# A change to a kernel

A Trainium2 kernel in raw Bass for eight cores. Each change is traced through the code before it is run; then its result is given, and at the end why.

## The inputs

From the reference program:

~~~python
D_MODEL = 1024
BATCH = 16
SEQ = 2048
DEPTH = 2
A_HEADS = 8
A_NOPE = 64
A_ROPE = 32
A_V = 64
A_Q_LORA = 256
A_KV_LORA = 128
ROPE_THETA = 10000.0
Q_BLOCK = 128
B_HEADS = 8
B_HEAD_DIM = 64
B_GROUPS = ((128, 1), (512, 4), (2048, 16))
C_HEADS = 8
C_KV_HEADS = 2
C_HEAD_DIM = 64
C_RADIUS = 128
N_BUCKETS = 32
MAX_DISTANCE = 1024
D_FF_DENSE = 2816
N_EXPERTS = 8
TOP_K = 2
D_FF_EXPERT = 3584
N_BRANCH = 3
EPS = 1e-6
NEG_INF = -1e30
A_COLS = A_Q_LORA + A_KV_LORA + A_ROPE
B_COLS = 3 * B_HEADS * B_HEAD_DIM
C_COLS = (C_HEADS + 2 * C_KV_HEADS) * C_HEAD_DIM
G_COLS = N_BRANCH * D_MODEL
IN_COLS = A_COLS + B_COLS + C_COLS + G_COLS
kernel_name = 'hybrid_gated_mla_dilated_swa_moe_encoder'
def setup_inputs(seed: int = 0) -> dict:
    key = jax.random.key(seed)
    ks = iter(jax.random.split(key, 32))
    n_dense = (DEPTH + 1) // 2
    n_moe = DEPTH // 2
    L = DEPTH
    def nrm(shape, scale):
        return jax.random.normal(next(ks), shape, jnp.float32) * scale
    def gain(shape):
        return 1.0 + nrm(shape, 0.05)
    return {
        'x': nrm((BATCH, SEQ, D_MODEL), 1.0),
        'norm1_g': gain((L, D_MODEL)),
        'w_in': nrm((L, D_MODEL, IN_COLS), D_MODEL ** -0.5),
        'q_norm_g': gain((L, A_Q_LORA)),
        'w_uq': nrm((L, A_Q_LORA, A_HEADS * (A_NOPE + A_ROPE)), A_Q_LORA ** -0.5),
        'kv_norm_g': gain((L, A_KV_LORA)),
        'w_ukv': nrm((L, A_KV_LORA, A_HEADS * (A_NOPE + A_V)), A_KV_LORA ** -0.5),
        'sink_logit': nrm((L, C_HEADS), 0.5),
        'rel_bias': nrm((N_BUCKETS, B_HEADS + C_HEADS), 0.5),
        'w_branch_a': nrm((L, A_HEADS * A_V, D_MODEL), (A_HEADS * A_V) ** -0.5),
        'w_branch_b': nrm((L, B_HEADS * B_HEAD_DIM, D_MODEL), (B_HEADS * B_HEAD_DIM) ** -0.5),
        'w_branch_c': nrm((L, C_HEADS * C_HEAD_DIM, D_MODEL), (C_HEADS * C_HEAD_DIM) ** -0.5),
        'w_out': nrm((L, D_MODEL, D_MODEL), D_MODEL ** -0.5),
        'norm2_g': gain((L, D_MODEL)),
        'ffn_w_gate': nrm((n_dense, D_MODEL, D_FF_DENSE), D_MODEL ** -0.5),
        'ffn_w_up': nrm((n_dense, D_MODEL, D_FF_DENSE), D_MODEL ** -0.5),
        'ffn_w_down': nrm((n_dense, D_FF_DENSE, D_MODEL), D_FF_DENSE ** -0.5),
        'router_w': nrm((n_moe, D_MODEL, N_EXPERTS), D_MODEL ** -0.5),
        'exp_w_gate': nrm((n_moe, N_EXPERTS, D_MODEL, D_FF_EXPERT), D_MODEL ** -0.5),
        'exp_w_up': nrm((n_moe, N_EXPERTS, D_MODEL, D_FF_EXPERT), D_MODEL ** -0.5),
        'exp_w_down': nrm((n_moe, N_EXPERTS, D_FF_EXPERT, D_MODEL), D_FF_EXPERT ** -0.5),
        'final_g': gain((D_MODEL,)),
    }
~~~

## The kernel

This version passes the check below. Parts that the changes do not touch are left out, as marked.

~~~python
import math
from contextlib import ExitStack
import numpy as np
import concourse.bass as bass
import concourse.mybir as mybir
from concourse.bass_utils import run_bass_kernel_spmd
F32 = mybir.dt.float32
BF16 = mybir.dt.bfloat16
I32 = mybir.dt.int32
AF = mybir.ActivationFunctionType
ALU = mybir.AluOpType
AX = mybir.AxisListType
S = 2048
D = 1024
KC = 8
NT = 4
TW = 512
NL = 2
A_COLS = 416
B0 = 416
C0 = 1952
G0 = 2720
IN_COLS = 5792
DFF = 2816
NE = 8
DFE = 3584
GW = 2048
EPS = 1e-6
NCORES = 8
NSEQ = 2
ENGS = ["pe", "act", "dve", "pool", "sp"]
SEM_ROLL = 24000
ARENA_GROUPS = ("Y", "A")
NG = DFE // 512
NTOK = NSEQ * S
BLK = 512
NBLK = NTOK * 2 // BLK + NE - 1
NPAD = NBLK - NTOK * 2 // BLK
TROWS = NE * NTOK + NPAD * BLK
XROWS = NTOK + BLK
RC_W8, RC_I, RC_B, RC_EO, RC_GP, RC_P = 0, 8, 16, 40, 48, 56
EVAC = "dve"
class Slot:
    def __init__(self, prog, name):
        self.sem = prog._new_sem("s_" + name)
        self.count = 0
class Prog:
# ... lines 48 to 61 left out
    def _new_sem(self, name):
        s = self.stack.enter_context(self.nc.semaphore(name))
        self.sems.append(s)
        return len(self.sems) - 1
# ... lines 66 to 85 left out
        for tok, kind in deps:
# ... lines 87 to 96 left out
    def _update(self, tok, reads, writes):
# ... lines 98 to 108 left out
        for k in writes:
            self.state[k] = [tok, []]
    def do_fence(self, groups):
        best = {}
        for g in groups:
            for t in self.fence.get(g, ()):
                if t[0] not in best or best[t[0]][1] < t[1]:
                    best[t[0]] = t
        dead = [k for k in self.state if k[0] in groups]
        for k in dead:
            st = self.state.pop(k)
            toks = list(st[1])
            if st[0] is not None:
                toks.append(st[0])
            for t in toks:
                if t[0] not in best or best[t[0]][1] < t[1]:
                    best[t[0]] = t
        for g in groups:
            self.fence[g] = list(best.values())
    def op(self, eng, fn, reads=(), writes=()):
        waits = self._deps(eng, reads, writes)
        if self.eng_cnt[eng] >= SEM_ROLL:
            self.nroll += 1
            self.eng_sem[eng] = self._new_sem("e_%s_%d" % (eng, self.nroll))
            self.eng_cnt[eng] = 0
        self.eng_cnt[eng] += 1
        tok = (self.eng_sem[eng], self.eng_cnt[eng], eng, False)
        self.ops[eng].append((fn, waits, self.eng_sem[eng], 1))
        self._update(tok, reads, writes)
    def dma(self, eng, fn, slot, reads=(), writes=()):
        waits = self._deps(eng, reads, writes)
        slot.count += 16
        tok = (slot.sem, slot.count, eng, True)
        self.ops[eng].append((fn, waits, slot.sem, 16))
        self._update(tok, reads, writes)
    def wait_all(self, eng, keys):
        waits = self._deps(eng, keys, ())
        self.ops[eng].append((None, waits, None, 0))
# ... lines 147 to 151 left out
            def run(e, lst):
                for fn, waits, semid, inc in lst:
                    for (sid, val) in waits:
                        e.wait_ge(sems[sid], val)
                    if fn is None:
                        continue
                    fn(e).then_inc(sems[semid], inc)
            @block.tensor
            def _(e):
                run(e, ops["pe"])
            @block.scalar
            def _(e):
                run(e, ops["act"])
            @block.vector
            def _(e):
                run(e, ops["dve"])
            @block.gpsimd
            def _(e):
                run(e, ops["pool"])
            @block.sync
            def _(e):
                run(e, ops["sp"])
def _t5_bucket(rel):
    nb = 16
    max_exact = 8
    ret = np.where(rel > 0, nb, 0)
    n = np.abs(rel)
    nf = np.maximum(n, 1).astype(np.float32)
    large = max_exact + (np.log(nf / np.float32(max_exact)) / np.float32(math.log(1024 / max_exact))
                         * np.float32(nb - max_exact)).astype(np.int32)
    large = np.minimum(large, nb - 1)
    return ret + np.where(n < max_exact, n, large)
def _const_tables():
    half = 16
# ... lines 186 to 196 left out
    mult = np.zeros((16, 4, 512), np.float32)
# ... lines 198 to 201 left out
    mult = mult.reshape(16, GW)
    ident = np.eye(128, dtype=np.float32)
    return rope, oh, mult, ident
def build(nseq=NSEQ, dbg=None, stop=99, do_tables=True, xp=0, flags=()):
    nc = bass.Bass("TRN2", target_bir_lowering=False)
    def din(name, shape, dt=F32):
        return nc.dram_tensor(name, list(shape), dt, kind="ExternalInput").ap()
# ... lines 209 to 223 left out
    c_tri_d = din("c_tri", [128, 128])
    c_tok_d = din("c_tok", [128, NTOK // 128], I32)
    c_tab_d = din("c_tab", [TROWS // 4, 8], I32)
    c_gbc_d = din("c_gbc", [2, 128, D])
    gains_d = din("gains", [128, 40])
    qg_d = din("qg", [128, 4])
    kvg_d = din("kvg", [128, 2])
    sinkb_d = din("sinkb", [128, 16])
    c_rope_d = din("c_rope", [128, S])
    c_oh_d = din("c_oh", [32, GW])
    c_mult_d = din("c_mult", [16, GW])
    c_ident_d = din("c_ident", [128, 128])
    out_d = nc.dram_tensor("out", [nseq, S, D], F32, kind="ExternalOutput").ap()
    ebf_d = [nc.dram_tensor("ebf%d" % i, [NE * NG * 128, 4096], BF16, kind="Internal").ap() for i in range(3)]
    tab_d = nc.dram_tensor("tab", [TROWS // 4, 8], I32, kind="Internal").ap()
    tab_rows = bass.AP(tab_d.tensor, 0, [[2, TROWS], [1, 2]])
    xres_d = nc.dram_tensor("xres", [XROWS, D], F32, kind="Internal").ap()
    h2_d = nc.dram_tensor("h2", [XROWS, D], BF16, kind="Internal").ap()
    out_flat = bass.AP(out_d.tensor, 0, [[D, nseq * S], [1, D]])
    gtab_d = nc.dram_tensor("gtab", [16, GW], BF16, kind="Internal").ap()
    tabb_d = nc.dram_tensor("tabb", [128, 8 * 640], BF16, kind="Internal").ap()
    tabc_d = nc.dram_tensor("tabc", [128, 8 * 384], BF16, kind="Internal").ap()
    vb_d = nc.dram_tensor("vb", [S, 768], BF16, kind="Internal").ap()
    dbg_d = None
    if dbg is not None:
        dbg_d = nc.dram_tensor("dbg", [128, 12 * S], BF16, kind="ExternalOutput").ap()
    with ExitStack() as st:
        P = Prog(nc, st)
        def sb(name, shape, dt):
            return st.enter_context(nc.sbuf_tensor(name, list(shape), dt))
        xT = sb("xT", [128, KC, S], F32)
        hT = sb("hT", [128, KC, S], BF16)
        arena = sb("arena", [128, 49152], BF16)
        wx = sb("wx", [128, 7168], BF16)
        ident = sb("ident", [128, 128], F32)
        onesb = sb("onesb", [128, 128], BF16)
        cst = sb("cst", [128, 8], F32)
        csum = sb("csum", [128, 8], F32)
        gains = sb("gains_sb", [128, 40], F32)
# ... lines 263 to 265 left out
        psall = st.enter_context(nc.psum_tensor("ps", [128, 4096], F32))
        ps = [psall[:, i * 512:(i + 1) * 512] for i in range(8)]
        def cv(off, n, dt=BF16):
            if dt == BF16:
                return arena[:, off:off + n]
            return arena[:, off:off + 2 * n].bitcast(F32)
        slots = {}
        def slot(name):
            if name not in slots:
                slots[name] = Slot(P, name)
            return slots[name]
        PSK = [("PS", i) for i in range(8)]
        def mm(out, lhsT, rhs, start, stop, reads, writes):
            P.op("pe", lambda e: e.matmul(out, lhsT=lhsT, rhs=rhs, start=start, stop=stop), reads, writes)
        def tr(out, in_, reads, writes):
            P.op("pe", lambda e: e.transpose(out, in_, ident[:]), reads, writes)
        def act(out, in_, func, reads, writes, scale=None, bias=None, accum=None):
            kw = {}
            if accum is not None:
                kw["accum_out"] = accum
            if scale is not None:
                kw["scale"] = scale
            if bias is not None:
                kw["bias"] = bias
            P.op("act", lambda e: e.activation(out=out, in_=in_, func=func, **kw), reads, writes)
        def cp(eng, out, in_, reads, writes):
            if eng == "act":
                P.op("act", lambda e: e.activation(out=out, in_=in_, func=AF.Copy), reads, writes)
            else:
                P.op(eng, lambda e: e.tensor_copy(out=out, in_=in_), reads, writes)
        def tt(out, in0, in1, op, reads, writes, eng="dve"):
            P.op(eng, lambda e: e.tensor_tensor(out=out, in0=in0, in1=in1, op=op), reads, writes)
        def ts(out, in0, s1, op0, reads, writes, s2=None, op1=None, eng="dve"):
            if op1 is None:
                P.op(eng, lambda e: e.tensor_scalar(out=out, in0=in0, scalar1=s1, scalar2=None, op0=op0), reads, writes)
            else:
                P.op(eng, lambda e: e.tensor_scalar(out=out, in0=in0, scalar1=s1, scalar2=s2, op0=op0, op1=op1),
                     reads, writes)
        def stt(out, in0, scalar, in1, op0, op1, reads, writes):
            P.op("dve", lambda e: e.scalar_tensor_tensor(out=out, in0=in0, scalar=scalar, in1=in1, op0=op0, op1=op1),
                 reads, writes)
        def recip(out, in_, reads, writes):
            P.op("dve", lambda e: e.reciprocal(out=out, in_=in_), reads, writes)
        def memset(eng, ap, val, writes):
            P.op(eng, lambda e: e.memset(ap, val), (), writes)
        def dma(eng, out, in_, sl, reads, writes):
            P.dma(eng, lambda e: e.dma_start(out=out, in_=in_), sl, reads, writes)
        def gather(out, src, idx, sl, reads, writes):
            P.dma("pool", lambda e: e.indirect_dma_start(out=out, out_offset=None, in_=src,
                                                         in_offset=bass.IndirectOffsetOnAxis(ap=idx, axis=0)), sl, reads, writes)
        def scatter(dst, idx, in_, sl, reads, writes, add):
            kw = dict(compute_op=ALU.add) if add else {}
            P.dma("pool", lambda e: e.indirect_dma_start(out=dst, out_offset=bass.IndirectOffsetOnAxis(ap=idx, axis=0),
                                                         in_=in_, in_offset=None, **kw), sl, reads, writes)
        exp_src = [exp_wg_d, exp_wu_d, exp_wd_d]
        precast_todo = [(w, e * NG + g) for e in range(NE) for g in range(NG) for w in range(3)]
        def precast(n):
            for _ in range(n):
                if precast_todo:
                    w, r = precast_todo.pop(0)
                    src = exp_src[w][r * 128:(r + 1) * 128, :].rearrange("p (a c) -> (p a) c", c=2048)
                    dst = ebf_d[w][r * 128:(r + 1) * 128, :].rearrange("p (a c) -> (p a) c", c=2048)
                    dma("pool", dst, src, slot("pre"), [], [("D", "ebf", w, r)])
        def fence():
            P.do_fence(ARENA_GROUPS)
# ... lines 331 to 380 left out
        U = 24576
# ... lines 382 to 385 left out
        SB = [0, 1, 2, 7]
        rd = cv(U + 13824, 512, F32)
        dtmp = cv(U + 14848, 512, F32)
        R = U + 15872
        TOP = 40960
# ... lines 391 to 393 left out
        RT = TOP + 6144
        def rmsnorm_tile(t, gcol, out_fn, out_keys_fn, nbank):
            tsl = slice(t * TW, (t + 1) * TW)
            xk = [("X", kc, t) for kc in range(KC)]
            act(sq, xT[:, :, tsl], AF.Square, xk, [("A", "sq")])
            for kc in range(KC):
                mm(ps[nbank][:, :], onesb[:], sq[:, kc, :], kc == 0, kc == KC - 1,
                   [("A", "sq"), ("C", "onesb")], [PSK[nbank]])
            act(sd, ps[nbank][:, :], AF.Sqrt, [PSK[nbank], ("C", "cst")], [("A", "sd")], scale=1.0 / D, bias=cst[:, 0:1])
            recip(rstd, sd, [("A", "sd")], [("A", "rstd")])
            for kc in range(KC):
                stt(out_fn(kc), xT[:, kc, tsl], gains[:, gcol + kc:gcol + kc + 1], rstd, ALU.mult, ALU.mult,
                    [("X", kc, t), ("A", "rstd"), ("C", "gains")], out_keys_fn(kc))
        def norm_to_h(gcol):
            for t in range(NT):
                tsl = slice(t * TW, (t + 1) * TW)
                rmsnorm_tile(t, gcol, lambda kc: hT[:, kc, tsl], lambda kc: [("H", kc, t)], 2 + (t % 2))
        def attention(Q, K, V, scale, h, qkeys, kkeys, vkey, ychunk0, fillers=()):
# ... lines 412 to 415 left out
            DEPTH = 3
# ... lines 417 to 426 left out
            def finalize(qt):
                qsl = slice(qt * TW, (qt + 1) * TW)
                ob = 3 + (qt % 2)
                recip(rd[nr, :], ps[ob][dr, :], [PSK[ob]], [("A", "rd")])
                tt(yT[nr, chunk, qsl], ps[ob][nr, :], rd[nr, :], ALU.mult, [PSK[ob], ("A", "rd")],
                   [("Y", chunk, qt, parity)])
            def pv_one():
                pb_, pkb, pqt, first, last = queue.pop(0)
                ob = 3 + (pqt % 2)
                mm(ps[ob][:, :], V[:, pkb, :], Pt[pb_], first, last, [("A", "Pt", pb_), vkey], [PSK[ob]])
                if last:
                    finalize(pqt)
# ... lines 439 to 456 left out
        def mixer_a(l):
# ... lines 458 to 525 left out
            def proj_chunks(h):
# ... lines 527 to 529 left out
                def mk_t(t):
                    def f():
                        tsl = slice(t * TW, (t + 1) * TW)
                        for kc in range(2):
                            mm(ps[5][:, :], Wq[:, kc, h, :], qnT[:, kc, tsl], kc == 0, kc == 1,
                               [("A", "Wq"), ("Y", "qnT", kc, t)], [PSK[5]])
                        tt(Qb[hb][:, tsl], ps[5][:, :], rope[:, tsl], ALU.mult, [PSK[5], ("Y", "rope")], [("A", "Q", hb, t)])
                        mm(ps[5][0:64, :], Wkv[:, h * 128:h * 128 + 64], kvnT[:, tsl], True, True,
                           [("A", "Wkv"), ("Y", "kvnT", t)], [PSK[5]])
                        cp(EVAC, Kb[hb][0:64, tsl], ps[5][0:64, :], [PSK[5]], [("A", "K", hb, t)])
                    return f
                def mk_v(half):
                    def f():
                        bank = 6
                        pv = ps[bank][:, :].rearrange("p (b c) -> p b c", b=8)
                        for j in range(8):
                            tb = half * 8 + j
                            mm(pv[:, j, :], kvnT[:, tb * 128:(tb + 1) * 128], Wkv[:, h * 128 + 64:h * 128 + 128], True, True,
                               [("A", "Wkv"), ("Y", "kvnT", tb // 4)], [PSK[bank]])
                        cp(EVAC, Vb[hb][:, half * 8:half * 8 + 8, voff:voff + 64], pv, [PSK[bank]], [("A", "V", hb)])
                    return f
# ... lines 551 to 563 left out
        def mixer_b(l):
# ... lines 565 to 576 left out
            def load_pair(pp):
                i = pp % 2
                for w in range(2):
                    c0 = B0 + w * 512 + pp * 128
                    dma("pool", Wqk[i][:, :, w * 128:(w + 1) * 128], win[:, :, c0:c0 + 128], slot("Wqk%d_%d" % (i, w)), [], [("W", "Wqk", i, w)])
                dma("sp", tabs[i].rearrange("p h c -> p (h c)"), tabb_d[:, pp * 1280:(pp + 1) * 1280], slot("tabl%d" % i), [("D", "tabb")], [("Y", "tabs", i)])
            def load_v(pp):
                i = pp % 2
                for r in range(4):
                    for o in range(3):
                        if o == 0:
                            src = bass.AP(vb_d.tensor, r * 512 * 768 + pp * 192, [[768, 128], [128 * 768, 4], [1, 192]])
                        elif o == 1:
                            src = bass.AP(vb_d.tensor, r * 768 + pp * 192, [[4 * 768, 128], [512 * 768, 4], [1, 192]])
                        else:
                            src = bass.AP(vb_d.tensor, r * 768 + pp * 192, [[16 * 768, 128], [4 * 768, 4], [1, 192]])
                        dma("sp", Vp[i][:, o, r * 4:r * 4 + 4, :], src, slot("Vp%d_%d_%d" % (i, o, r)), vbk, [("A", "Vp", i, o, r)])
# ... lines 594 to 596 left out
                def mk(w, t):
                    def f():
                        tsl = slice(t * TW, (t + 1) * TW)
                        for kc in range(KC):
                            mm(ps[7][:, :], Wqk[i][:, kc, w * 128:(w + 1) * 128], hT[:, kc, tsl], kc == 0, kc == KC - 1,
                               [("W", "Wqk", i, w), ("H", kc, t)], [PSK[7]])
                        if w == 0:
                            dst = Qp[i][:, 64:2112].rearrange("p (r a) -> p r a", r=4)[:, :, t * 128:(t + 1) * 128]
                            cp("dve", dst, ps[7].rearrange("p (a r) -> p r a", r=4), [PSK[7]], [("A", "Q", i, t)])
                        else:
                            cp("dve", Kp[i][:, tsl], ps[7], [PSK[7]], [("A", "K", i, t)])
                    return f
# ... lines 609 to 612 left out
            def head_steps(h):
# ... lines 614 to 617 left out
                Q, K, V = Qp[i], Kp[i], Vp[i]
# ... lines 619 to 655 left out
            def finalize(h):
                nr = slice(64 * (h % 2), 64 * (h % 2) + 64)
                dr = slice(64 - 64 * (h % 2), 128 - 64 * (h % 2))
                chunk = 4 + h // 2
                for r in range(4):
                    rd_ = rdb[r % 2]
                    act(rd_[nr, :], ps[r][dr, :], AF.Ln, [PSK[r]], [("W", "rdb", r % 2)])
                    act(rd_[nr, :], rd_[nr, :], AF.Exp, [("W", "rdb", r % 2)], [("W", "rdb", r % 2)], scale=-1.0)
                    tt(yT[nr, chunk, r::4], ps[r][nr, :], rd_[nr, :], ALU.mult, [PSK[r], ("W", "rdb", r % 2)],
                       [("Y", chunk, r, h % 2)])
            queue = []
            def pv_one():
                h, b, pv, last = queue.pop(0)
                i = (h // 2) % 2
                for n_, (o, v, r, oc, pc, first) in enumerate(pv):
                    mm(ps[r][:, oc], v, Pb[b][:, pc], first, last and n_ >= len(pv) - 4,
                       [("A", "Pb", b)] + [("A", "Vp", i, o, x) for x in range(4)], [PSK[r]])
                if last:
                    finalize(h)
# ... lines 675 to 724 left out
            def load_q(q):
                for w in range(2):
                    c0 = C0 + (q + 4 * w) * 64
                    dma("pool", Wq[q % 2][:, :, w * 64:(w + 1) * 64], win[:, :, c0:c0 + 64], slot("Wcq%d_%d" % (q % 2, w)), [], [("A", "Wcq", q % 2, w)])
            def proj_q(q):
                i = q % 2
                def mk(t):
                    def f():
                        for kc in range(KC):
                            mm(ps[7][:, :], Wq[i][:, kc, :], hT[:, kc, t * TW:(t + 1) * TW], kc == 0, kc == KC - 1,
                               [("A", "Wcq", i, 0), ("A", "Wcq", i, 1), ("H", kc, t)], [PSK[7]])
                        cp("dve", Qc[i][:, 128 + t * TW:128 + (t + 1) * TW], ps[7][:, :], [PSK[7]], [("A", "Q", i, t)])
                    return f
                return [mk(t) for t in range(NT)]
            def mk_k(t):
                for kc in range(KC):
                    mm(ps[6][:, :], Wkv[:, kc, 0:128], hT[:, kc, t * TW:(t + 1) * TW], kc == 0, kc == KC - 1,
                       [("A", "Wkvc"), ("H", kc, t)], [PSK[6]])
                cp("act", Kc[:, t * TW:(t + 1) * TW], ps[6][:, :], [PSK[6]], [("A", "K", t)])
            def mk_v(b4):
                bank = 4 + b4 % 2
                for j in range(4):
                    tb = 4 * b4 + j
                    for kc in range(KC):
                        mm(ps[bank][:, j * 128:(j + 1) * 128], hT[:, kc, tb * 128:(tb + 1) * 128], Wkv[:, kc, 128:256], kc == 0, kc == KC - 1,
                           [("A", "Wkvc"), ("H", kc, b4)], [PSK[bank]])
                cp("act", Vc[:, b4 * 4:b4 * 4 + 4, :].rearrange("p b (x c) -> p b x c", x=3)[:, :, 0::2, :],
                   ps[bank].rearrange("p (b w c) -> p b w c", b=4, w=2), [PSK[bank]], [("A", "V", b4)])
# ... lines 753 to 758 left out
            def finalize(h, t, bank, n):
                nr = slice(64 * (h % 2), 64 * (h % 2) + 64)
                ni = slice(64 * (h // 4), 64 * (h // 4) + 64)
                di = slice(64 - 64 * (h // 4), 128 - 64 * (h // 4))
                chunk = 8 + h // 2
                col = l * 8 + h
                rd_ = rdc[n % 2]
                rk = ("A", "rdc", n % 2)
                act(rd_[ni, :], ps[bank][di, :], AF.Ln, [PSK[bank], ("C", "esink")], [rk], bias=esink[di, col:col + 1])
                act(rd_[ni, :], rd_[ni, :], AF.Exp, [rk], [rk], scale=-1.0)
                tt(yT[nr, chunk, t * TW:(t + 1) * TW], ps[bank][ni, :], rd_[ni, :], ALU.mult, [PSK[bank], rk], [("Y", chunk, t, h % 2)])
# ... lines 770 to 885 left out
        def ffn_groups(wg_ap, wu_ap, wd_ap, dff, gcount):
            WG = [cv(i * 4096, 4096).rearrange("p (k c) -> p k c", k=8) for i in range(2)]
            WU = [cv(8192 + i * 4096, 4096).rearrange("p (k c) -> p k c", k=8) for i in range(2)]
            WD = [cv(16384 + i * 4096, 4096).rearrange("p (j c) -> p j c", j=4) for i in range(2)]
# ... lines 890 to 928 left out
        def ffn_dense(l):
            norm_to_h(l * 16 + 8)
            fence()
            ffn_groups(ffn_wg_d[0], ffn_wu_d[0], ffn_wd_d[0], DFF, [0])
# ... lines 933 to 938 left out
        def park(s):
# ... lines 940 to 950 left out
            m1, m2, dd, ee, d1, d2, mw = [sm[:, i, :] for i in range(7)]
            ent = [arena[:, 24240 + i * 32:24272 + i * 32].bitcast(I32).rearrange("p (j k c) -> p j k c", j=4, k=2) for i in range(4)]
            dix = [arena[:, 24400 + i * 16:24416 + i * 16].bitcast(I32).rearrange("p (k j) -> p k j", k=2) for i in range(4)]
            zrow = cv(24480, D)
            dma("sp", wrg, router_d[0].rearrange("(k p) e -> p k e", p=128), slot("wr"), [], [("A", "wr")])
            dma("sp", rtc, c_rt_d, slot("c_rt"), [], [("A", "rtc")])
            dma("sp", ctok, c_tok_d, slot("c_tok"), [], [("A", "ctok")])
            dma("sp", gbc, c_gbc_d[0], slot("gbc"), [], [("A", "gbc")])
            dma("pool", tri, c_tri_d, slot("c_tri"), [], [("A", "tri")])
            for kc in range(KC):
                ts(wrg[:, kc, :], wrg[:, kc, :], gains[:, 24 + kc:25 + kc], ALU.mult, [("A", "wr"), ("C", "gains")], [("A", "wrg", kc)])
            if s == 0:
                memset("pool", zrow, 0.0, [("A", "zrow")])
                for i in range(BLK // 128):
                    r0 = NTOK + i * 128
                    dma("sp", h2_d[r0:r0 + 128, :], zrow, slot("zrow"), [("A", "zrow")], [("D", "h2", r0 // 128)])
            def w8(n):
                return rtc[:, RC_W8:RC_W8 + 8].unsqueeze(1).broadcast_to([128, n, 8])
            def bc(ap):
                return ap.unsqueeze(2).broadcast_to([128, 4, 8])
            def first_max(src, mx, oh, skey, mkey, okey):
                P.op("dve", lambda e: e.tensor_reduce(out=mx, in_=src, axis=AX.X, op=ALU.max), [skey], [mkey])
                tt(tmp, src, bc(mx), ALU.is_equal, [skey, mkey], [("A", "rtmp")])
                tt(tmp, tmp, w8(4), ALU.mult, [("A", "rtmp"), ("A", "rtc")], [("A", "rtmp")])
                P.op("dve", lambda e: e.tensor_reduce(out=mw, in_=tmp, axis=AX.X, op=ALU.max), [("A", "rtmp")], [("A", "mw")])
                tt(oh, tmp, bc(mw), ALU.is_equal, [("A", "rtmp"), ("A", "mw")], [okey])
            for t in range(NT):
                ti = t % 2
                for j in range(4):
                    tb = t * 4 + j
                    xi = ti * 4 + j
                    tok0 = s * S + tb * 128
                    tsl = slice(tb * 128, (tb + 1) * 128)
                    for half in range(2):
                        bank = (2 * tb + half) % 4
                        pv = ps[bank][:, :].rearrange("p (k c) -> p k c", k=4)
# ... lines 987 to 1026 left out
                for j in range(4):
                    prev = csum[:] if j == 0 else Cf[:, j - 1, :]
                    pk = ("C", "csum") if j == 0 else ("A", "Cf", j - 1)
                    cp("dve", Cv[:, j, :], prev, [pk], [("A", "Cb")])
                    tt(Cf[:, j, :], prev, Mv[:, j, :], ALU.add, [pk, ("A", "Mb")], [("A", "Cf", j)])
                cp("dve", csum[:], Cf[:, 3, :], [("A", "Cf", 3)], [("C", "csum")])
                rb = 4 + ti
                mm(ps[rb][:, 0:32], tri, Mb, True, False, [("A", "tri"), ("A", "Mb")], [PSK[rb]])
                mm(ps[rb][:, 0:32], onesb[:], Cb, False, True, [("C", "onesb"), ("A", "Cb")], [PSK[rb]])
                tt(rk, ps[rb][:, 0:32].rearrange("p (j e) -> p j e", j=4),
                   rtc[:, RC_EO:RC_EO + 8].unsqueeze(1).broadcast_to([128, 4, 8]), ALU.add, [PSK[rb], ("A", "rtc")], [("A", "rk")])
                for k, (oh, ok, dk) in enumerate(((oh1, ("A", "oh1"), d1), (oh2, ("A", "oh2"), d2))):
                    tt(tmp, rk, oh, ALU.mult, [("A", "rk"), ok], [("A", "rtmp")])
                    P.op("dve", lambda e, dk=dk: e.tensor_reduce(out=dk, in_=tmp, axis=AX.X, op=ALU.add), [("A", "rtmp")], [("A", "d", k)])
                    cp("dve", dix[t][:, k, :], dk, [("A", "d", k)], [("A", "dix", t)])
                for j in range(4):
                    for k in range(2):
                        scatter(tab_rows, dix[t][:, k, j:j + 1], ent[t][:, j, k, :], slot("scat"),
                                [("A", "dix", t), ("A", "ent", t), ("D", "tab")], [("D", "tab", s, t, j, k)], False)
        def moe_blocks():
            P.do_fence(("X", "H", "Y", "A", "M"))
            dma("sp", rtc, c_rt_d, slot("c_rt"), [], [("A", "rtc")])
            cp("act", identb, ident[:], [("C", "ident")], [("A", "identb")])
            xb = xT[:].rearrange("p k s -> p (k s)").bitcast(BF16)
            hb = hT[:].rearrange("p k s -> p (k s)")
            WG = [xb[:, i * 4096:(i + 1) * 4096].rearrange("p (k c) -> p k c", k=8) for i in range(3)]
            WU = [xb[:, 12288 + i * 4096:12288 + (i + 1) * 4096].rearrange("p (k c) -> p k c", k=8) for i in range(3)]
            hgT = [xb[:, 24576 + i * 4096:24576 + (i + 1) * 4096].rearrange("p (k c) -> p k c", k=8) for i in range(2)]
            actb = hb[:, 0:14336].rearrange("p (j s) -> p j s", j=28)
            sgt = [hb[:, 14336 + i * 512:14848 + i * 512] for i in range(2)]
            WD = [cv(g * 4096, 4096).rearrange("p (j c) -> p j c", j=4) for g in range(NG)]
            hg = [cv(28672 + i * 4096, 4096).rearrange("p (j c) -> p j c", j=4) for i in range(2)]
            osb = [cv(36864 + i * 2048, D, F32) for i in range(4)]
            B = 45056
            cnt = cv(B, 8, F32)
            nbl = cv(B + 16, 8, F32)
            bend = cv(B + 32, 8, F32)
            c3 = cv(B + 48, 64, F32).rearrange("p (a b) -> p a b", a=8)
            cmp_ = cv(B + 176, NBLK * 8, F32).rearrange("p (b e) -> p b e", b=NBLK)
            eb = cv(B + 560, NBLK, F32)
            bs = cv(B + 608, NBLK, F32)
            xw = cv(B + 656, NBLK * NG, F32).rearrange("p (b g) -> p b g", b=NBLK)
            ixw = arena[:, B + 980:B + 980 + 2 * NBLK * NG].bitcast(I32).rearrange("p (b g) -> p b g", b=NBLK)
            ixt = arena[:, B + 1304:B + 1304 + 2 * NBLK].bitcast(I32)
            ent = [arena[:, B + 1360 + i * 16:B + 1376 + i * 16].bitcast(I32).rearrange("p (j c) -> p j c", j=4) for i in range(3)]
            def red(out, in_, op, reads, writes):
                P.op("dve", lambda e: e.tensor_reduce(out=out, in_=in_, axis=AX.X, op=op), reads, writes)
            cb = cv(B + 1420, 8)
            cp("dve", cb, csum[:], [("C", "csum")], [("M", "cb")])
            mm(ps[0][:, 0:8], onesb[:], cb, True, True, [("C", "onesb"), ("M", "cb")], [PSK[0]])
            cp("dve", cnt, ps[0][:, 0:8], [PSK[0]], [("M", "cnt")])
            tt(c3, cnt.unsqueeze(2).broadcast_to([128, 8, 8]), rtc[:, RC_I:RC_I + 8].unsqueeze(1).broadcast_to([128, 8, 8]),
               ALU.is_gt, [("M", "cnt"), ("A", "rtc")], [("M", "c3")])
            red(nbl, c3, ALU.add, [("M", "c3")], [("M", "nbl")])
            cp("dve", bend[:, 0:1], nbl[:, 0:1], [("M", "nbl")], [("M", "bend")])
            for e in range(1, NE):
                tt(bend[:, e:e + 1], bend[:, e - 1:e], nbl[:, e:e + 1], ALU.add, [("M", "nbl"), ("M", "bend")], [("M", "bend")])
            bio = rtc[:, RC_B:RC_B + NBLK]
            tt(cmp_, bio.unsqueeze(2).broadcast_to([128, NBLK, 8]), bend.unsqueeze(1).broadcast_to([128, NBLK, 8]), ALU.is_ge,
               [("M", "bend"), ("A", "rtc")], [("M", "cmp")])
            red(eb, cmp_, ALU.add, [("M", "cmp")], [("M", "eb")])
            tt(cmp_, cmp_, nbl.unsqueeze(1).broadcast_to([128, NBLK, 8]), ALU.mult, [("M", "cmp"), ("M", "nbl")], [("M", "cmp")])
            red(bs, cmp_, ALU.add, [("M", "cmp")], [("M", "bs")])
            tt(bs, bio, bs, ALU.subtract, [("M", "bs"), ("A", "rtc")], [("M", "bs")])
            ts(bs, bs, BLK / 4.0, ALU.mult, [("M", "bs"), ("A", "rtc")], [("M", "bs")], s2=rtc[:, RC_P:RC_P + 1], op1=ALU.add)
            stt(bs, eb, NTOK / 4.0, bs, ALU.mult, ALU.add, [("M", "eb"), ("M", "bs")], [("M", "bs")])
            cp("dve", ixt, bs, [("M", "bs")], [("M", "ixt")])
            ts(eb, eb, NE - 1.0, ALU.min, [("M", "eb")], [("M", "eb")], s2=NG * 128.0, op1=ALU.mult)
# ... lines 1095 to 1100 left out
            def load_w(T):
                b, g = divmod(T, NG)
                if b >= NBLK:
                    return
                i = T % 3
                for w, buf, nm in ((0, WG, "WG"), (1, WU, "WU")):
                    gather(buf[i].rearrange("p k c -> p (k c)"), ebf_d[w], ixw[:, b, g:g + 1], slot("%s%d" % (nm, i)),
                           [("M", "ixw"), ebk[w]], [("M", nm, i)])
            def load_d(b, g):
                gather(WD[g].rearrange("p j c -> p (j c)"), ebf_d[2], ixw[:, b, g:g + 1], slot("WD%d" % g),
                       [("M", "ixw"), ebk[2]], [("M", "WD", g)])
            def load_h(b):
                ei = b % 3
                hi = b % 2
                gather(ent[ei].rearrange("p j c -> p (j c)"), tab_d, ixt[:, b:b + 1], slot("ent%d" % ei),
                       [("M", "ixt"), ("D", "tab")] + (tabk if b == 0 else []), [("M", "ent", ei)])
                for j in range(4):
                    gather(hg[hi][:, j, :], h2_d, ent[ei][:, j, 0:1], slot("hg%d_%d" % (hi, j)),
                           [("M", "ent", ei)] + (h2k if b == 0 else []), [("M", "hg", hi, j)])
            def transp(b):
                hi = b % 2
                for kc2 in range(4):
                    bank = 4 + kc2
                    pv = ps[bank][:, :].bitcast(BF16).rearrange("p (k c) -> p k c", k=2)
                    for k2 in range(2):
                        kc = kc2 * 2 + k2
                        for j in range(4):
                            o = pv[:, k2, j * 128:(j + 1) * 128]
                            i_ = hg[hi][:, j, kc * 128:(kc + 1) * 128]
                            P.op("pe", lambda e, o=o, i_=i_: e.transpose(o, i_, identb), [("M", "hg", hi, j), ("A", "identb")], [PSK[bank]])
                    cp("act" if kc2 % 2 else "dve", hgT[hi][:, kc2 * 2:kc2 * 2 + 2, :], pv, [PSK[bank]], [("M", "hgT", hi, kc2)])
            load_h(0)
            for T in range(3):
                load_w(T)
            transp(0)
            n = 0
            osbn = 0
            for b in range(NBLK):
                hi = b % 2
                ei = b % 3
                for g in range(NG):
                    T = b * NG + g
# ... lines 1143 to 1148 left out
                               [("M", "WG", wi), ("M", "hgT", hi, kc // 2)], [PSK[gb]])
                        for kc in range(KC):
                            mm(ps[2 + gb][:, :], WU[wi][:, kc, j * 128:(j + 1) * 128], hgT[hi][:, kc, :], kc == 0, kc == KC - 1,
                               [("M", "WU", wi), ("M", "hgT", hi, kc // 2)], [PSK[2 + gb]])
                        act(sgt[gb], ps[gb][:, :], AF.Silu, [PSK[gb]], [("M", "sgt", gb)])
                        tt(actb[:, g * 4 + j, :], ps[2 + gb][:, :], sgt[gb], ALU.mult, [PSK[2 + gb], ("M", "sgt", gb)],
                           [("M", "act", g * 4 + j)])
                    load_d(b, g)
                    load_w(T + 3)
                    if g == 2 and b + 1 < NBLK:
                        load_h(b + 1)
                if b + 1 < NBLK:
                    transp(b + 1)
                for tb in range(4):
                    oi = osbn % 4
                    osbn += 1
                    for half in range(2):
                        ob = 4 + (2 * tb + half) % 4
                        for j in range(28):
                            mm(ps[ob][:, :], actb[:, j, tb * 128:(tb + 1) * 128], WD[j // 4][:, j % 4, half * 512:(half + 1) * 512],
                               j == 0, j == 27, [("M", "act", j), ("M", "WD", j // 4)], [PSK[ob]])
                        ts(osb[oi][:, half * 512:(half + 1) * 512], ps[ob][:, :], ent[ei].bitcast(F32)[:, tb, 1:2], ALU.mult,
                           [PSK[ob], ("M", "ent", ei)], [("M", "osb", oi, half)])
                    rd_ = [("M", "osb", oi, 0), ("M", "osb", oi, 1), ("M", "ent", ei)]
                    if b == 0:
                        rd_ += [("D", "xres", i) for i in range(NTOK // 128)]
                    else:
                        rd_ += [("D", "xr", b - 1, i) for i in range(4)]
                    scatter(xres_d, ent[ei][:, tb, 0:1], osb[oi], slot("add%d" % oi), rd_, [("D", "xr", b, tb)], True)
        def finish():
            P.do_fence(("X", "H", "Y", "A", "M"))
            gbc = cv(0, D, F32)
            xt = [cv(2048 + i * 2048, D, F32) for i in range(8)]
            ot = [cv(18432 + i * 2048, D, F32) for i in range(4)]
            junk = cv(26624, D)
            ss = cv(27648, 32, F32)
            dma("sp", gbc, c_gbc_d[1], slot("gbc"), [], [("A", "gbc")])
            xrk = [("D", "xr", b, i) for b in range(NBLK) for i in range(4)]
            nb = NTOK // 128
            for tb in range(nb):
                dma("sp", xt[tb % 8], xres_d[tb * 128:(tb + 1) * 128, :], slot("xt%d" % (tb % 8)), xrk if tb == 0 else [], [("A", "xt", tb % 8)])
                act(junk, xt[tb % 8], AF.Square, [("A", "xt", tb % 8)], [("A", "junk"), ("A", "ss", tb)], accum=ss[:, tb:tb + 1])
                act(ss[:, tb:tb + 1], ss[:, tb:tb + 1], AF.Sqrt, [("A", "ss", tb), ("C", "cst")], [("A", "ss", tb)], scale=1.0 / D, bias=cst[:, 0:1])
                recip(ss[:, tb:tb + 1], ss[:, tb:tb + 1], [("A", "ss", tb)], [("A", "ss", tb)])
                stt(ot[tb % 4], xt[tb % 8], ss[:, tb:tb + 1], gbc, ALU.mult, ALU.mult, [("A", "xt", tb % 8), ("A", "ss", tb), ("A", "gbc")],
                    [("A", "ot", tb % 4)])
                q = "act" if tb % 2 else "sp"
                dma(q, out_flat[tb * 128:(tb + 1) * 128, :], ot[tb % 4], slot("out%d" % (tb % 4)), [("A", "ot", tb % 4)], [("D", "out", tb)])
        for s in range(nseq):
            fence()
            xs = [cv(i * 2048, 1024, F32) for i in range(2)]
            for tb in range(16):
                bi = tb % 2
                dma("sp", xs[bi], x_d[s, tb * 128:(tb + 1) * 128, :], slot("xs%d" % bi), [], [("A", "xs", bi)])
                for half in range(2):
                    bank = (2 * tb + half) % 2
                    pv = ps[bank][:, :].rearrange("p (k c) -> p k c", k=4)
                    for k4 in range(4):
                        kc = half * 4 + k4
                        tr(pv[:, k4, :], xs[bi][:, kc * 128:(kc + 1) * 128], [("A", "xs", bi), ("C", "ident")], [PSK[bank]])
                    cp("act" if half == 0 else "dve", xT[:, half * 4:half * 4 + 4, tb * 128:(tb + 1) * 128], pv, [PSK[bank]],
                       [("X", half * 4 + k4, tb // 4) for k4 in range(4)])
            for l in range(NL):
                base = l * 10
# ... lines 1213 to 1220 left out
                if stop >= base + 3:
                    mixer_b(l)
                    fence()
                P.do_fence(("W",))
                if stop >= base + 4:
                    mixer_c(l)
# ... lines 1227 to 1231 left out
                    gate_phase(l)
                    fence()
                if stop >= base + 6:
                    if l % 2 == 0:
                        ffn_dense(l)
                    else:
                        park(s)
                    fence()
        moe_blocks()
        finish()
        final_keys = [("D", "out", tb) for tb in range(NTOK // 128)]
        if dbg is not None:
            final_keys.append(("D", "dbg"))
        P.wait_all("sp", final_keys)
        P.emit()
    return nc
class KeyList(tuple):
    pass
def _flat(keys):
    out = []
    for k in keys:
        if isinstance(k, KeyList):
            out.extend(k)
        else:
            out.append(k)
    return out
def _host_consts(inp):
    rope, oh, mult, ident = _const_tables()
# ... lines 1260 to 1282 left out
    gbc = np.stack([np.broadcast_to(np.asarray(g, np.float32)[None, :], (128, D))
                    for g in (inp["norm2_g"][1], inp["final_g"])])
    return dict(c_rt=rt, c_tri=tri, c_tok=tok, c_tab=np.ascontiguousarray(tab.reshape(TROWS // 4, 8)),
                c_gbc=np.ascontiguousarray(gbc), gains=gains, qg=qg, kvg=kvg, sinkb=sinkb, c_rope=rope, c_oh=oh, c_mult=mult, c_ident=ident)
_W_NAMES = ["w_in", "w_uq", "w_ukv", "rel_bias", "w_branch_a", "w_branch_b", "w_branch_c", "w_out",
            "ffn_w_gate", "ffn_w_up", "ffn_w_down", "router_w"]
def kernel(**inputs):
    inp = {k: np.asarray(v) for k, v in inputs.items()}
    consts = _host_consts(inp)
    shared = {k: np.ascontiguousarray(inp[k], dtype=np.float32) for k in _W_NAMES}
    shared.update(consts)
    for k in ("exp_w_gate", "exp_w_up"):
        w = np.asarray(inp[k][0], np.float32).reshape(NE, 8, 128, NG, 512)
        shared[k] = np.ascontiguousarray(w.transpose(0, 3, 2, 1, 4)).reshape(NE * NG * 128, 4096)
    w = np.asarray(inp["exp_w_down"][0], np.float32).reshape(NE, NG, 4, 128, D)
    shared["exp_w_down"] = np.ascontiguousarray(w.transpose(0, 1, 3, 2, 4)).reshape(NE * NG * 128, 4096)
    x = np.ascontiguousarray(inp["x"], dtype=np.float32)
    nc = build(NSEQ)
    in_maps = []
    for c in range(NCORES):
        m = dict(shared)
        m["x"] = x[c * NSEQ:(c + 1) * NSEQ]
        in_maps.append(m)
    res = run_bass_kernel_spmd(nc, in_maps, core_ids=list(range(NCORES)))
    out = np.concatenate([np.asarray(r["out"]) for r in res.results], axis=0)
    return out.astype(np.float32)
~~~

## The check

Each version is built for the chip and then run in the instruction-level simulator with its race detector on. The run must end, and the outputs must be finite and agree with the reference within bounds. A version can fail by a data race, a semaphore race, a deadlock, NaN or inf, wrong values, a read of memory that it has not written, or a refusal by the build. The simulator fills memory that was never written with NaN and refuses most reads of bytes that still belong to an earlier tile.

## Change 1, to the kernel above

~~~diff
--- before.py
+++ after.py
@@ -233,13 +233,12 @@
     c_oh_d = din("c_oh", [32, GW])
     c_mult_d = din("c_mult", [16, GW])
     c_ident_d = din("c_ident", [128, 128])
-    out_d = nc.dram_tensor("out", [nseq, S, D], F32, kind="ExternalOutput").ap()
+    out_d = nc.dram_tensor("out", [XROWS, D], F32, kind="ExternalOutput").ap()
     ebf_d = [nc.dram_tensor("ebf%d" % i, [NE * NG * 128, 4096], BF16, kind="Internal").ap() for i in range(3)]
     tab_d = nc.dram_tensor("tab", [TROWS // 4, 8], I32, kind="Internal").ap()
     tab_rows = bass.AP(tab_d.tensor, 0, [[2, TROWS], [1, 2]])
     xres_d = nc.dram_tensor("xres", [XROWS, D], F32, kind="Internal").ap()
     h2_d = nc.dram_tensor("h2", [XROWS, D], BF16, kind="Internal").ap()
-    out_flat = bass.AP(out_d.tensor, 0, [[D, nseq * S], [1, D]])
     gtab_d = nc.dram_tensor("gtab", [16, GW], BF16, kind="Internal").ap()
     tabb_d = nc.dram_tensor("tabb", [128, 8 * 640], BF16, kind="Internal").ap()
     tabc_d = nc.dram_tensor("tabc", [128, 8 * 384], BF16, kind="Internal").ap()
@@ -964,6 +963,8 @@
                 for i in range(BLK // 128):
                     r0 = NTOK + i * 128
                     dma("sp", h2_d[r0:r0 + 128, :], zrow, slot("zrow"), [("A", "zrow")], [("D", "h2", r0 // 128)])
+                    for hf in range(2):
+                        dma("sp", xres_d[r0:r0 + 128, hf * 512:(hf + 1) * 512], zrow.bitcast(F32), slot("zrx"), [("A", "zrow")], [("D", "xres", r0 // 128, hf)])
             def w8(n):
                 return rtc[:, RC_W8:RC_W8 + 8].unsqueeze(1).broadcast_to([128, n, 8])
             def bc(ap):
@@ -1044,7 +1045,7 @@
                         scatter(tab_rows, dix[t][:, k, j:j + 1], ent[t][:, j, k, :], slot("scat"),
                                 [("A", "dix", t), ("A", "ent", t), ("D", "tab")], [("D", "tab", s, t, j, k)], False)
         def moe_blocks():
-            P.do_fence(("X", "H", "Y", "A", "M"))
+            P.do_fence(("X", "H", "Y", "A", "W", "M"))
             dma("sp", rtc, c_rt_d, slot("c_rt"), [], [("A", "rtc")])
             cp("act", identb, ident[:], [("C", "ident")], [("A", "identb")])
             xb = xT[:].rearrange("p k s -> p (k s)").bitcast(BF16)
@@ -1057,6 +1058,10 @@
             WD = [cv(g * 4096, 4096).rearrange("p (j c) -> p j c", j=4) for g in range(NG)]
             hg = [cv(28672 + i * 4096, 4096).rearrange("p (j c) -> p j c", j=4) for i in range(2)]
             osb = [cv(36864 + i * 2048, D, F32) for i in range(4)]
+            xrow = [wx[:, i * 2048:(i + 1) * 2048].bitcast(F32) for i in range(2)]
+            gbc = wx[:, 4096:6144].bitcast(F32)
+            junk = wx[:, 6144:7168]
+            dma("sp", gbc, c_gbc_d[1], slot("gbc"), [], [("M", "gbc")])
             B = 45056
             cnt = cv(B, 8, F32)
             nbl = cv(B + 16, 8, F32)
@@ -1072,6 +1077,7 @@
             def red(out, in_, op, reads, writes):
                 P.op("dve", lambda e: e.tensor_reduce(out=out, in_=in_, axis=AX.X, op=op), reads, writes)
             cb = cv(B + 1420, 8)
+            fss = [cv(B + 1432 + i * 2, 1, F32) for i in range(2)]
             cp("dve", cb, csum[:], [("C", "csum")], [("M", "cb")])
             mm(ps[0][:, 0:8], onesb[:], cb, True, True, [("C", "onesb"), ("M", "cb")], [PSK[0]])
             cp("dve", cnt, ps[0][:, 0:8], [PSK[0]], [("M", "cnt")])
@@ -1117,6 +1123,12 @@
                 for j in range(4):
                     gather(hg[hi][:, j, :], h2_d, ent[ei][:, j, 0:1], slot("hg%d_%d" % (hi, j)),
                            [("M", "ent", ei)] + (h2k if b == 0 else []), [("M", "hg", hi, j)])
+            def load_x(b):
+                ei = b % 3
+                rd_ = [("D", "xres", i) for i in range(NTOK // 128)] + [("D", "xres", i, hf) for i in range(NTOK // 128, XROWS // 128) for hf in range(2)] if b == 0 else [("D", "xr", b - 1, i) for i in range(4)]
+                for tb in range(4):
+                    gather(osb[tb], xres_d, ent[ei][:, tb, 0:1], slot("xg%d" % tb), [("M", "ent", ei)] + rd_,
+                           [("M", "osb", tb, 0), ("M", "osb", tb, 1)])
             def transp(b):
                 hi = b % 2
                 for kc2 in range(4):
@@ -1155,6 +1167,8 @@
                            [("M", "act", g * 4 + j)])
                     load_d(b, g)
                     load_w(T + 3)
+                    if g == 3:
+                        load_x(b)
                     if g == 2 and b + 1 < NBLK:
                         load_h(b + 1)
                 if b + 1 < NBLK:
@@ -1167,33 +1181,19 @@
                         for j in range(28):
                             mm(ps[ob][:, :], actb[:, j, tb * 128:(tb + 1) * 128], WD[j // 4][:, j % 4, half * 512:(half + 1) * 512],
                                j == 0, j == 27, [("M", "act", j), ("M", "WD", j // 4)], [PSK[ob]])
-                        ts(osb[oi][:, half * 512:(half + 1) * 512], ps[ob][:, :], ent[ei].bitcast(F32)[:, tb, 1:2], ALU.mult,
-                           [PSK[ob], ("M", "ent", ei)], [("M", "osb", oi, half)])
-                    rd_ = [("M", "osb", oi, 0), ("M", "osb", oi, 1), ("M", "ent", ei)]
-                    if b == 0:
-                        rd_ += [("D", "xres", i) for i in range(NTOK // 128)]
-                    else:
-                        rd_ += [("D", "xr", b - 1, i) for i in range(4)]
-                    scatter(xres_d, ent[ei][:, tb, 0:1], osb[oi], slot("add%d" % oi), rd_, [("D", "xr", b, tb)], True)
-        def finish():
-            P.do_fence(("X", "H", "Y", "A", "M"))
-            gbc = cv(0, D, F32)
-            xt = [cv(2048 + i * 2048, D, F32) for i in range(8)]
-            ot = [cv(18432 + i * 2048, D, F32) for i in range(4)]
-            junk = cv(26624, D)
-            ss = cv(27648, 32, F32)
-            dma("sp", gbc, c_gbc_d[1], slot("gbc"), [], [("A", "gbc")])
-            xrk = [("D", "xr", b, i) for b in range(NBLK) for i in range(4)]
-            nb = NTOK // 128
-            for tb in range(nb):
-                dma("sp", xt[tb % 8], xres_d[tb * 128:(tb + 1) * 128, :], slot("xt%d" % (tb % 8)), xrk if tb == 0 else [], [("A", "xt", tb % 8)])
-                act(junk, xt[tb % 8], AF.Square, [("A", "xt", tb % 8)], [("A", "junk"), ("A", "ss", tb)], accum=ss[:, tb:tb + 1])
-                act(ss[:, tb:tb + 1], ss[:, tb:tb + 1], AF.Sqrt, [("A", "ss", tb), ("C", "cst")], [("A", "ss", tb)], scale=1.0 / D, bias=cst[:, 0:1])
-                recip(ss[:, tb:tb + 1], ss[:, tb:tb + 1], [("A", "ss", tb)], [("A", "ss", tb)])
-                stt(ot[tb % 4], xt[tb % 8], ss[:, tb:tb + 1], gbc, ALU.mult, ALU.mult, [("A", "xt", tb % 8), ("A", "ss", tb), ("A", "gbc")],
-                    [("A", "ot", tb % 4)])
-                q = "act" if tb % 2 else "sp"
-                dma(q, out_flat[tb * 128:(tb + 1) * 128, :], ot[tb % 4], slot("out%d" % (tb % 4)), [("A", "ot", tb % 4)], [("D", "out", tb)])
+                        osl = slice(half * 512, (half + 1) * 512)
+                        stt(osb[oi][:, osl], ps[ob][:, :], ent[ei].bitcast(F32)[:, tb, 1:2], osb[oi][:, osl], ALU.mult, ALU.add,
+                            [PSK[ob], ("M", "ent", ei), ("M", "osb", oi, 0), ("M", "osb", oi, 1)], [("M", "osb", oi, half)])
+                    ok = [("M", "osb", oi, 0), ("M", "osb", oi, 1)]
+                    xi = osbn % 2
+                    act(junk, osb[oi], AF.Square, ok, [("M", "junk"), ("M", "fss", xi)], accum=fss[xi])
+                    act(fss[xi], fss[xi], AF.Sqrt, [("M", "fss", xi), ("C", "cst")], [("M", "fss", xi)], scale=1.0 / D, bias=cst[:, 0:1])
+                    recip(fss[xi], fss[xi], [("M", "fss", xi)], [("M", "fss", xi)])
+                    stt(xrow[xi], osb[oi], fss[xi], gbc, ALU.mult, ALU.mult, ok + [("M", "fss", xi), ("M", "gbc")], [("M", "xrow", xi)])
+                    scatter(xres_d, ent[ei][:, tb, 0:1], osb[oi], slot("add%d" % oi), ok + [("M", "ent", ei)], [("D", "xr", b, tb)], False)
+                    prev = [("D", "out", b - 1, i) for i in range(4)] if b else []
+                    scatter(out_d, ent[ei][:, tb, 0:1], xrow[xi], slot("fin%d" % xi), [("M", "xrow", xi), ("M", "ent", ei)] + prev,
+                            [("D", "out", b, tb)], False)
         for s in range(nseq):
             fence()
             xs = [cv(i * 2048, 1024, F32) for i in range(2)]
@@ -1238,8 +1238,7 @@
                         park(s)
                     fence()
         moe_blocks()
-        finish()
-        final_keys = [("D", "out", tb) for tb in range(NTOK // 128)]
+        final_keys = [("D", "out", b, tb) for b in range(NBLK) for tb in range(4)]
         if dbg is not None:
             final_keys.append(("D", "dbg"))
         P.wait_all("sp", final_keys)
@@ -1304,5 +1303,5 @@
         m["x"] = x[c * NSEQ:(c + 1) * NSEQ]
         in_maps.append(m)
     res = run_bass_kernel_spmd(nc, in_maps, core_ids=list(range(NCORES)))
-    out = np.concatenate([np.asarray(r["out"]) for r in res.results], axis=0)
+    out = np.concatenate([np.asarray(r["out"])[:NTOK].reshape(NSEQ, S, D) for r in res.results], axis=0)
     return out.astype(np.float32)
~~~

### Trace

1. Hunks in order.
 - `out_d` becomes `[XROWS, D]` (4096+512 = 4608 rows) and `out_flat` goes.
 - `park` at s == 0 adds 8 DMAs of zeros into xres rows 4096..4607, slot `zrx`.
 - The fence of `moe_blocks` gains group "W".
 - `xrow` x2, `gbc` and `junk` are views of `wx`; `fss` x2 sits at arena B+1432.
 - `load_x(b)` gathers xres rows into `osb[0..3]`, slots `xg0..3`, called at g == 3.
 - The tail of a block becomes multiply-add into osb, a row norm, a plain scatter to xres and a plain scatter to out.
 - `finish` goes, the final keys become ("D","out",b,tb), and the host slices `[:NTOK]`.

2. Zero fill. `zrow = cv(24480, D)` is 1024 bf16 columns, or 2048 bytes. `zrow.bitcast(F32)` is [128, 512], and the destination `hf * 512:(hf + 1) * 512` is also [128, 512]. The byte start 48960 is a multiple of 4. Rows r0 are 4096, 4224, 4352 and 4480, each with two halves, so all 512 extra rows are covered. The keys ("D","xres",32..35,hf) differ from the three-part keys ("D","xres",i). `load_x(0)` lists `range(32, 36)` with both hf, the same names. The eight DMAs share one semaphore; the last token is 128. Could an intermediate count pass a wait early? The only printed wait that needs the data covers all eight tokens, so it includes 128, the full count. How `_deps` merges them is left out; if it keeps only the highest token, the wait is for 128 alone.

3. Precedence in `rd_ = [...] + [...] if b == 0 else [...]`: the conditional binds loosest, so b = 0 takes both initial lists and b > 0 takes the four `xr` keys of b-1. That is the intended meaning.

4. The `wx` views. Columns 0..2047, 2048..4095, 4096..6143 and 6144..7167 fill 7168 exactly, without overlap. `xrow` and `gbc` are 1024 fp32; `junk` is 1024 bf16. Earlier users of wx hold keys such as ("W","Wqk",i,w) and ("W","rdb",..). New keys are in "M". `do_fence(("X","H","Y","A","W","M"))` pools the tokens of all these groups and stores them under each one, M included. Without "W" these views would have lacked those waits; the line supplies them. Some users of wx are in left-out lines.

5. `fss`: B+1432..1433 and B+1434..1435. `ent` ends at B+1408 and `cb` covers B+1420..1427. No printed view overlaps; lines 1095 to 1100 are left out. The start is even, hence fp32 aligned.

6. Does `accum=fss[xi]` add to an old value? The removed `finish` used the same accumulator form into arena bytes never cleared for it and gave right sums, which means overwriting. Square writes, Sqrt rewrites, `recip` rewrites, and `stt` reads, each chained by key ("M","fss",xi). The next Square on this xi, two rows later, waits on that stt as a reader.

7. Operand legality. First stt: in0 is PSUM fp32, the scalar is [P,1] in SBUF, in1 is osb in SBUF, and the output is osb in place. The Trainium skill's PSUM page permits one tensor input from PSUM on VectorE. The output and in1 are the same elements at the same positions, so no shifted overlap arises. Second stt: osb and gbc both start at partition 0, so their quadrants agree. Activation inputs and outputs are SBUF.

8. Loop by hand, b = 0. At g == 2 `load_h(1)` fills ent[1]. At g == 3 `load_x(0)` reads ent[0], waits for the initial xres tokens, and fills osb[0..3]; the M fence covers the first touch. Tail tb = 0: oi = 0, osbn becomes 1, xi = 1. tb = 1: oi = 1, xi = 0; tb = 2: xi = 1; tb = 3: xi = 0. Since osbn advances by 4 per block, oi always equals tb, which matches `osb[tb]` in `load_x`.

9. b = 1. `load_x(1)` waits ("D","xr",0,0..3) and so reads updated rows. Writing osb[tb] also waits for the readers of its keys, among them Square, the row stt and the scatter. ent[1] is intact, because `load_h(2)` wrote ent[2]. At b = 3, ent[0] was reloaded during b = 2 after the readers of b = 0, whose scatters and stts list ("M","ent",0). At b = 22, the last, no `load_h` follows and `load_x(22)` still runs.

10. Removed waits: the scatter no longer lists the initial xres keys or `xr` of b-1. Is xres then written too early? The gather of the same block waited for exactly these on the pool queue, earlier in program order, and the scatter also needs osb, whose stt needs that gather. The order survives.

11. No key orders scatter (b,0) directly behind gather (b,3). Do they touch the same row? An expert's list names a token once, as the two picks are different experts, so real rows in one block are disjoint. Padding rows come from `c_tab`, built in left-out host lines. The 512 spare rows and block starts that are multiples of 512 allow one distinct row per position. The passing version had the four scatters of a block unordered too, with accumulation, so duplicate rows there would already have been conflicting accesses.

12. Lost update across blocks: gather b+1 follows all four writes of b, so the read-add-write is serial. The replacement of accumulation by plain write is exact.

13. Output order: the out scatter lists ("D","out",b-1,0..3). A token's two visits lie in different blocks, the later one writes the full sum, normalised, last. The first visit's partial row is overwritten. Every token is visited twice, so rows 0..4095 are written. Slots: `fin1` has its next scatter only after the stt rewrote xrow[1], which waited for the previous scatter; one in flight per semaphore. The same holds for `xg` and `add`.

14. Padding rows: h2 is zero and xres is zero, so the sum is 0, the mean 0, the root sqrt(eps), and the reciprocal finite. Spare rows of out that no block names would stay unwritten, but `[:NTOK]` drops them.

15. Deadlock: every dependency points to an instruction earlier in the generation order, including `load_x(b)` behind the scatters of b-1. No cycle can form. `wait_all` lists all 92 out keys, using the names the scatters write.

16. Weighing: no step leads to a failure. The riskiest access is the xres gather beside scatters of its own block and after those of the last; `[("D", "xr", b - 1, i) for i in range(4)]` closes the cross-block part and disjoint rows close the rest. Remaining risk lies in unseen padding indices and unseen uses of wx. The forecast is that the version passes.

Verdict before the run: it passes the check (chance of passing: 86 in 100).

### Result

The version passed the check. It also gave the right result on a Trainium2 chip.

## Why change 1 passed

A near version produced NaN or inf:

~~~text
NonfiniteError: xres has 129024 nan elements, 98.4375% of the runs that the gather moves
~~~

From that version to this one:

~~~diff
--- before.py
+++ after.py
@@ -964,4 +964,6 @@
                     r0 = NTOK + i * 128
                     dma("sp", h2_d[r0:r0 + 128, :], zrow, slot("zrow"), [("A", "zrow")], [("D", "h2", r0 // 128)])
+                    for hf in range(2):
+                        dma("sp", xres_d[r0:r0 + 128, hf * 512:(hf + 1) * 512], zrow.bitcast(F32), slot("zrx"), [("A", "zrow")], [("D", "xres", r0 // 128, hf)])
             def w8(n):
                 return rtc[:, RC_W8:RC_W8 + 8].unsqueeze(1).broadcast_to([128, n, 8])
@@ -1124,5 +1126,5 @@
             def load_x(b):
                 ei = b % 3
-                rd_ = [("D", "xres", i) for i in range(NTOK // 128)] if b == 0 else [("D", "xr", b - 1, i) for i in range(4)]
+                rd_ = [("D", "xres", i) for i in range(NTOK // 128)] + [("D", "xres", i, hf) for i in range(NTOK // 128, XROWS // 128) for hf in range(2)] if b == 0 else [("D", "xr", b - 1, i) for i in range(4)]
                 for tb in range(4):
                     gather(osb[tb], xres_d, ent[ei][:, tb, 0:1], slot("xg%d" % tb), [("M", "ent", ei)] + rd_,
~~~

The case turns on padding entries. `load_x` gathers `xres_d` rows named by `ent[ei][:, tb, 0:1]`, and the unused entries of an expert's last block name spare rows 4096 to 4607; the host lines that build them are left out, but the zero fill of the same rows in `h2_d` and the repair fit this. The near version differs only in lacking the zero fill in `park` and its keys in `rd_`.

Its message counts 129024 nan elements, 98.4375% of what the gather moves. One gather moves 128 × 1024 = 131072 elements, and 129024 is 126 × 1024, so 126 of its 128 rows had never been written. The message names xres but not the rows; that zeroing rows 4096 to 4607, with the matching waits, removed the fault shows that they are spare rows.

Before the change no gather read xres: the old tail added into it by `scatter(..., True)`, and `finish` loaded only rows below `NTOK`. The new read-add-write puts those rows into `osb`, so they need a value first.

The line that supplies it is `dma("sp", xres_d[r0:r0 + 128, hf * 512:(hf + 1) * 512], zrow.bitcast(F32), ...)`: 4 row groups × 2 halves cover all 512 rows. `rd_` waits for the same keys at b = 0. Later blocks wait for ("D","xr",b-1,i), so a second visit reads the first one's sum. The rule comes from the message and the check's NaN fill.

The trace in hindsight. The forecast was right. Step 2 decided it: it counts rows 4096 to 4607, both halves, and matches the four-part keys to `rd_`, which is exactly what the near version lacks. Step 14 adds that those rows stay finite. 

Step 11 rested on left-out host lines for distinct padding rows, and partly on what the earlier version did; step 4 on unseen users of `wx`, step 5 on the left-out arena lines, and step 6 on inferring that the accumulator output overwrites. The pass in the simulator, with its race detector on, settles these there; the right result on the chip agrees. Step 16 named the gather beside the scatters as the riskiest access, while the near fault lay in the unwritten spare rows.

To carry over. When a scatter-add becomes gather, add and plain scatter, check that every row the indices can name, padding rows included, is written before the first gather, and that the gather waits on those writes under the same keys.
